# Merging the two indexer-score steps of each layer into one, with their dot products spread over three PSUM banks, and moving the first top-k rounds later

A Trainium2 kernel in raw Bass, reviewed for correctness before it was run.

## The reference

~~~python
import math
import jax, jax.numpy as jnp
from jax import lax
import numpy as np
D_MODEL = 1024
BATCH = 1
SEQ = 256
DEPTH = 2
CHUNK = 64
Q_BLOCK = 128
SPARSE_Q_BLOCK = 64
D_MIX = D_MODEL
D_A = D_MIX // 2
D_B = D_MIX - D_A
HEAD_DIM = 64
A_HEADS = D_A // HEAD_DIM
B_HEADS = D_B // (2 * HEAD_DIM)
B_VDIM = 2 * HEAD_DIM
IDX_HEADS = 4
IDX_DIM = 64
TOPK_MAX = 256
ROPE_THETA = 500000.0
ROT_DIM = HEAD_DIM // 4
EPS = 1e-6
D_PLE = 256
NEG_INF = -1e30
D_IN = 3 * D_A + IDX_HEADS * IDX_DIM + IDX_DIM + IDX_HEADS + D_A + 4 * D_B
kernel_name = "hybrid_dsa_diffattn_sandwich_ple"
def _rmsnorm(x, g):
    x32 = x.astype(jnp.float32)
    y = x32 * lax.rsqrt(jnp.mean(x32 * x32, axis=-1, keepdims=True) + EPS)
    return (y * g.astype(jnp.float32)).astype(x.dtype)
def _rope_tables(seq, dtype):
    pos = jnp.arange(seq, dtype=jnp.float32)
    inv = ROPE_THETA ** (-jnp.arange(0, ROT_DIM, 2, dtype=jnp.float32) / ROT_DIM)
    ang = pos[:, None] * inv[None, :]
    return jnp.cos(ang).astype(dtype), jnp.sin(ang).astype(dtype)
def _partial_rope(x, cos, sin):
    half = ROT_DIM // 2
    x1 = x[..., :half]
    x2 = x[..., half:ROT_DIM]
    c = cos[None, :, None, :]
    s = sin[None, :, None, :]
    return jnp.concatenate([x1 * c - x2 * s, x2 * c + x1 * s, x[..., ROT_DIM:]], axis=-1)
def _to_blocks(a, blk):
    b, s = a.shape[:2]
    return a.reshape((b, s // blk, blk) + a.shape[2:]).swapaxes(0, 1)
def _from_blocks(a):
    nb, b, blk = a.shape[:3]
    return a.swapaxes(0, 1).reshape((b, nb * blk) + a.shape[3:])
def _split_in(z):
    sizes = (D_A, D_A, D_A, IDX_HEADS * IDX_DIM, IDX_DIM, IDX_HEADS, D_A,
             B_HEADS * 2 * HEAD_DIM, B_HEADS * 2 * HEAD_DIM, B_HEADS * B_VDIM, D_B)
    offs = [int(o) for o in np.cumsum(sizes)[:-1]]
    return jnp.split(z, offs, axis=-1)
def _dsa_attention(q, k, v, qi, ki, wi, top_k):
    seq = q.shape[1]
    spos = jnp.arange(seq, dtype=jnp.int32)
    ki32 = ki.astype(jnp.float32)
    def block(args):
        qb, qib, wib, tpos = args
        limit = (tpos // CHUNK + 1) * CHUNK
        dots = jnp.einsum('bqhd,bsd->bqhs', qib.astype(jnp.float32), ki32) * (IDX_DIM ** -0.5)
        iscore = jnp.einsum('bqhs,bqh->bqs', jax.nn.relu(dots), wib.astype(jnp.float32))
        adm = spos[None, :] < limit[:, None]
        iscore = jnp.where(adm[None], iscore, -jnp.inf)
        _, idx = lax.top_k(iscore, top_k)
        valid = idx < limit[None, :, None]
        kg = jax.vmap(lambda kk, ii: kk[ii])(k, idx)
        vg = jax.vmap(lambda vv, ii: vv[ii])(v, idx)
        logits = jnp.einsum('bqhd,bqkhd->bhqk', qb, kg).astype(jnp.float32) * (HEAD_DIM ** -0.5)
        logits = jnp.where(valid[:, None], logits, NEG_INF)
        probs = jax.nn.softmax(logits, axis=-1).astype(v.dtype)
        return jnp.einsum('bhqk,bqkhd->bqhd', probs, vg)
    out = lax.map(block, (_to_blocks(q, SPARSE_Q_BLOCK), _to_blocks(qi, SPARSE_Q_BLOCK),
                          _to_blocks(wi, SPARSE_Q_BLOCK), spos.reshape(-1, SPARSE_Q_BLOCK)))
    out = _from_blocks(out)
    return out.reshape(out.shape[0], seq, -1)
def _diff_attention(q, k, v, lam, lam_init, sub_g):
    seq = q.shape[1]
    spos = jnp.arange(seq, dtype=jnp.int32)
    schunk = spos // CHUNK
    def block(args):
        qb, tpos = args
        allowed = schunk[None, :] <= (tpos // CHUNK)[:, None]
        logits = jnp.einsum('bqhcd,bshcd->bchqs', qb, k).astype(jnp.float32) * (HEAD_DIM ** -0.5)
        logits = jnp.where(allowed, logits, NEG_INF)
        probs = jax.nn.softmax(logits, axis=-1)
        attn = (probs[:, 0] - lam * probs[:, 1]).astype(v.dtype)
        return jnp.einsum('bhqs,bshe->bqhe', attn, v)
    out = _from_blocks(lax.map(block, (_to_blocks(q, Q_BLOCK), spos.reshape(-1, Q_BLOCK))))
    out = _rmsnorm(out, sub_g) * (1.0 - lam_init)
    return out.reshape(out.shape[0], seq, -1)
def setup_inputs(seed: int = 0) -> dict:
    key = jax.random.key(seed)
    ks = jax.random.split(key, 14)
    f32 = jnp.float32
    def nrm(k, shape, scale):
        return jax.random.normal(k, shape, f32) * scale
    return {
        "x": nrm(ks[0], (BATCH, SEQ, D_MODEL), 1.0),
        "p": nrm(ks[1], (DEPTH, BATCH, SEQ, D_PLE), 1.0),
        "pre_norm_g": 1.0 + nrm(ks[2], (DEPTH, D_MODEL), 0.02),
        "w_in": nrm(ks[3], (DEPTH, D_MODEL, D_IN), D_MODEL ** -0.5),
        "w_out": nrm(ks[4], (DEPTH, D_MIX, D_MODEL), D_MIX ** -0.5),
        "post_norm_g": 1.0 + nrm(ks[5], (DEPTH, D_MODEL), 0.02),
        "lambda_q1": nrm(ks[6], (DEPTH, HEAD_DIM), 0.1),
        "lambda_k1": nrm(ks[7], (DEPTH, HEAD_DIM), 0.1),
        "lambda_q2": nrm(ks[8], (DEPTH, HEAD_DIM), 0.1),
        "lambda_k2": nrm(ks[9], (DEPTH, HEAD_DIM), 0.1),
        "subln_g": 1.0 + nrm(ks[10], (DEPTH, B_VDIM), 0.02),
        "w_ple_gate": nrm(ks[11], (DEPTH, D_MODEL, D_MODEL), D_MODEL ** -0.5),
        "w_ple_proj": nrm(ks[12], (DEPTH, D_PLE, D_MODEL), D_PLE ** -0.5),
        "ple_norm_g": 1.0 + nrm(ks[13], (DEPTH, D_MODEL), 0.02),
    }
def reference(x, p, pre_norm_g, w_in, w_out, post_norm_g, lambda_q1, lambda_k1, lambda_q2,
              lambda_k2, subln_g, w_ple_gate, w_ple_proj, ple_norm_g):
    bsz, seq, _ = x.shape
    top_k = min(TOPK_MAX, seq // 4)
    cos, sin = _rope_tables(seq, x.dtype)
    for i in range(DEPTH):
        h = _rmsnorm(x, pre_norm_g[i])
        z = h @ w_in[i]
        qa, ka, va, qi, ki, wi, ga, qb, kb, vb, gb = _split_in(z)
        qa = _partial_rope(qa.reshape(bsz, seq, A_HEADS, HEAD_DIM), cos, sin)
        ka = _partial_rope(ka.reshape(bsz, seq, A_HEADS, HEAD_DIM), cos, sin)
        va = va.reshape(bsz, seq, A_HEADS, HEAD_DIM)
        qi = _partial_rope(qi.reshape(bsz, seq, IDX_HEADS, IDX_DIM), cos, sin)
        ki = _partial_rope(ki[:, :, None, :], cos, sin)[:, :, 0, :]
        wi = wi * (IDX_HEADS ** -0.5)
        oa = _dsa_attention(qa, ka, va, qi, ki, wi, top_k)
        qb = _partial_rope(qb.reshape(bsz, seq, B_HEADS * 2, HEAD_DIM), cos, sin).reshape(bsz, seq, B_HEADS, 2, HEAD_DIM)
        kb = _partial_rope(kb.reshape(bsz, seq, B_HEADS * 2, HEAD_DIM), cos, sin).reshape(bsz, seq, B_HEADS, 2, HEAD_DIM)
        vb = vb.reshape(bsz, seq, B_HEADS, B_VDIM)
        lam_init = 0.8 - 0.6 * math.exp(-0.3 * i)
        lam = (jnp.exp(jnp.sum(lambda_q1[i].astype(jnp.float32) * lambda_k1[i].astype(jnp.float32)))
               - jnp.exp(jnp.sum(lambda_q2[i].astype(jnp.float32) * lambda_k2[i].astype(jnp.float32)))
               + lam_init)
        ob = _diff_attention(qb, kb, vb, lam, lam_init, subln_g[i])
        y = jnp.concatenate([oa * jax.nn.silu(ga), ob * jax.nn.silu(gb)], axis=-1) @ w_out[i]
        x = x + _rmsnorm(y, post_norm_g[i])
        gate = jax.nn.sigmoid(x @ w_ple_gate[i])
        e = (p[i] @ w_ple_proj[i]) * gate
        x = x + _rmsnorm(e, ple_norm_g[i])
    return x
_drawn_inputs = setup_inputs
def setup_inputs(seed=0):
    import zlib
    import numpy as np
    out = dict(_drawn_inputs(seed))
    spreads = {}
    factors = {}
    for name, (base, spread) in spreads.items():
        noise = np.random.default_rng([zlib.crc32(name.encode()), seed]).standard_normal(out[name].shape)
        drawn = base * np.exp(spread * noise) if base else spread * noise
        out[name] = __import__('jax').numpy.asarray(drawn.astype(out[name].dtype))
    for name, factor in factors.items():
        out[name] = (out[name] * factor).astype(out[name].dtype)
    return out
~~~

## The kernel before

This version passed the check below.

Parts that the change does not touch are left out, as marked.

~~~python
import math
from contextlib import ExitStack
import concourse.bass as bass
from concourse import mybir
DEPTH, SEQ, D_MODEL, D_PLE = 2, 256, 1024, 256
P = 128
NB = SEQ // P
KT = D_MODEL // P
HEAD = 64
CHUNK = 64
TOPK = min(256, SEQ // 4)
D_HALF = D_MODEL // 2
A_HEADS, B_HEADS, IDX_HEADS = 8, 4, 4
ROT = HEAD // 4
EPS = 1e-6
NEG = -1e30
INADMISSIBLE = -1e38
TAKEN = -3e38
IDX_W = IDX_HEADS * HEAD + HEAD + IDX_HEADS
N = 512
_sizes = [D_HALF, D_HALF, D_HALF, IDX_HEADS * HEAD, HEAD, IDX_HEADS, D_HALF, D_HALF, D_HALF, D_HALF, D_HALF]
_off = [sum(_sizes[:i]) for i in range(len(_sizes))]
COL = dict(QA=_off[0], KA=_off[1], VA=_off[2], IDX=_off[3], GA=_off[6], QB=_off[7], KB=_off[8], VB=_off[9],
           GB=_off[10])
KU = 2
IN_CHUNKS = ["IDX", "QB", "KB", "VB", "QA", "KA", "VA", "GB", "GA"]
UNITS = [("PLE", n, 0, KU, N) for n in range(2)]
for _c in IN_CHUNKS:
    UNITS += [(_c, 0, k, KU, IDX_W if _c == "IDX" else N) for k in range(0, KT, KU)]
WO_K = [4, 6, 0, 2]
for _c in ("WO", "WG"):
    UNITS += [(_c, n, k, KU, N) for n in range(2) for k in (WO_K if _c == "WO" else range(0, KT, KU))]
U = len(UNITS)
FIRST = {}
for _i, _u in enumerate(UNITS):
    FIRST.setdefault(_u[0], _i)
FIRST_OF = {}
for _i, _u in enumerate(UNITS):
    FIRST_OF.setdefault((_u[0], _u[1]), _i)
LAST_OF = {(_u[0], _u[1]): _i for _i, _u in enumerate(UNITS)}
UQ = KT // KU
B0_ORDER = [("PLE", 0), ("PLE", 1)] + [(c, 0) for c in IN_CHUNKS] + [("WO", 0), ("WO", 1), ("WG", 0), ("WG", 1)]
RAW_SLOTS, SLOTS = 5, 10
START = [1, 2, 5, 8, 11, 11, 16, 17, 18, 19]
HOLD = 2
LEAD, PACE = 8, 1.75
WARM = 4, 8
UE = KU * N
PLACE = dict(
    TI=0,
    D=3,
    lam=4,
    QB=[4, 2],
    KB=[9, 12],
    QA=[25, 29],
    KA=[33, 37],
    S=[12, 15, 18, 35, 41, 43],
    E=[13, 16, 24, 37, 42, 44],
    R=[16, 16, 19, 19, 24, 24, 40, 43, 44, 44, 44, 45],
    PT=[19, 23, 26, 41, 42, 44, 45, 50, 51],
    PV=[20, 25, 28, 43, 50, 52],
    hv=[21, 27],
    hn=[23, 31],
    topk=[[0, 0, 2, 6, 6, 7, 10, 11], [12, 24, 24, 25, 26, 26, 27, 31]],
    y=[51, 52, 53])
def layer_steps(L):
    out = []
    def mms(chunk, order, side):
        for i, (u, b) in enumerate(order):
            out.append(("mm", FIRST[chunk] + u, b))
            out.extend(side.get(i, ()))
    both = [(u, b) for u in range(UQ) for b in range(NB)]
    one = lambda b, n=UQ: [(u, b) for u in range(n)]
    ple = [(n, b) for n in range(2) for b in range(NB)]
    t8 = lambda src, b: [("t8", src, b, 0), ("t8", src, b, 1)]
    y8 = lambda b, half: [("t8", "y", b, half)]
    if L == 0:
        out += [("pT", 0), ("pre", 0, 0)]
        mms("PLE", ple, {0: [("pre", 1, 0)], 2: t8("h", 0), 3: t8("h", 1)})
        mms("IDX", both, {})
        mms("QB", both, {3: [("TI", 0)], 5: [("D", 0)]})
    else:
        out += [("ple0", 1, 1, L - 1)]
        mms("PLE", ple, {0: t8("h", 0) + [("psq", 1, 1, L - 1), ("ple1", 1, L - 1)], 2: [("pre", 1, L)]})
        mms("IDX", one(0), {})
        mms("QB", one(0), {1: t8("h", 1)})
        mms("IDX", one(1), {})
        mms("QB", one(1), {1: [("TI", 0)], 3: [("D", 0)]})
    mid = [[] for _ in range(7 * len(both))]
    placed = [(PLACE["TI"], ("TI", 1)), (PLACE["D"], ("D", 1)), (PLACE["lam"], ("lam",))]
    for kind in ("S", "E", "R", "PT", "PV"):
        placed += [(i, (kind, n)) for n, i in enumerate(PLACE[kind])]
    for kind in ("hv", "hn"):
        placed += [(i, (kind, b)) for b, i in enumerate(PLACE[kind])]
    for chunk in ("QB", "KB", "QA", "KA"):
        placed += [(i, ("T", chunk, b)) for b, i in enumerate(PLACE[chunk])]
    for b in range(NB):
        placed += [(i, ("topk", b, r)) for r, i in enumerate(PLACE["topk"][b])]
    placed += [(PLACE["y"][0], ("t8", "y", 0, 1)), (PLACE["y"][1], ("t8", "y", 0, 0)), (PLACE["y"][2], ("ylo", 0))]
    rank = {"PV": 1, "PT": 2, "T": 3, "TI": 3, "D": 3.5, "S": 4, "E": 5, "hv": 6, "hn": 7, "R": 8, "topk": 9,
            "lam": 10, "t8": 11, "ylo": 12}
    for i, step in sorted(placed, key=lambda q: (q[0], rank[q[1][0]], q[1][1:])):
        mid[i].append(step)
    for c, chunk in enumerate(["KB", "VB", "QA", "KA", "VA", "GB"]):
        mms(chunk, both, dict(enumerate(mid[c * len(both):(c + 1) * len(both)])))
    mms("GA", one(0) + one(1), dict(enumerate(mid[6 * len(both):])))
    mixed = [(u, 0) for u in (0, 1, 2, 3, 4)] + [(u, 1) for u in (0, 1)] + [(u, 0) for u in (5, 6, 7)] \
        + [(u, 1) for u in (2, 3, 4, 5, 6, 7)]
    mms("WO", mixed, {0: y8(1, 1), 3: y8(1, 0), 4: [("ylo", 1), ("post0", 0, 0)], 10: [("post0", 0, 1)], 11: [("post1", 0), ("post0", 1, 0)],
                      14: t8("x", 0) + ([("pT", L + 1)] if L + 1 < DEPTH else [])})
    mms("WG", mixed, {0: [("post0", 1, 1)], 1: [("post1", 1)], 3: t8("x", 1), 4: [("ple0", 0, 0, L), ("psq", 0, 0, L)],
                      10: [("ple0", 0, 1, L), ("psq", 0, 1, L)], 11: [("ple1", 0, L), ("ple0", 1, 0, L)],
                      12: ([("pre", 0, L + 1)] if L + 1 < DEPTH else []) + [("psq", 1, 0, L)]})
    if L + 1 == DEPTH:
        out += [("ple0", 1, 1, L), ("psq", 1, 1, L), ("ple1", 1, L)]
    return out
def all_steps():
    steps = [(L, s) for L in range(DEPTH) for s in layer_steps(L)]
# ... lines 119 to 121 left out
    for i, pos in enumerate(pieces):
# ... lines 123 to 125 left out
        if L and u < 2 and i - first_use[L * U] < HOLD:
            held.add(i)
    latest = {}
    for g in reversed(range(DEPTH * U)):
# ... lines 130 to 145 left out
def build(nc, x, p, pre_norm_g, w_in, w_out, post_norm_g, lambda_q1, lambda_k1, lambda_q2, lambda_k2, subln_g,
          w_ple_gate, w_ple_proj, ple_norm_g, rope, out):
    fp32, f32r, bf16 = mybir.dt.float32, mybir.dt.float32r, mybir.dt.bfloat16
    ALU, ACT, AX = mybir.AluOpType, mybir.ActivationFunctionType, mybir.AxisListType
    STEPS, HIGH, LOW = all_steps()
    ctx = ExitStack()
    with ctx:
        def sb(name, shape, dt=fp32):
            return ctx.enter_context(nc.sbuf_tensor(name, shape, dt))
        def sem(name):
            return ctx.enter_context(nc.semaphore(name))
# ... lines 157 to 210 left out
        proj = [ctx.enter_context(nc.psum_tensor(f"proj{i}", [P, N], fp32)) for i in range(4)]
        sc = [ctx.enter_context(nc.psum_tensor(f"sc{i}", [P, N], fp32)) for i in range(2)]
        tr = ctx.enter_context(nc.psum_tensor("tr", [P, N], fp32))
        pv = ctx.enter_context(nc.psum_tensor("pv", [P, N], fp32))
# ... lines 215 to 246 left out
        def bank_of(chunk, n, b):
            if chunk == "PLE":
                return 2 * (1 - n) + b
            if chunk in ("WO", "WG"):
                return (2 if b == 0 else 0) + n
            return 2 * (IN_CHUNKS.index(chunk) % 2) + b
        def wait_sum(eng, L, chunk, n, b):
            if b == 0:
# ... lines 255 to 257 left out
        Z_ORDER = ["QB", "KB", "QA", "KA"]
        def z_view(chunk, b):
            half = Z_ORDER.index(chunk) % 2
            return work[:, b, half * N:(half + 1) * N]
        tr_steps = [s for s in layer_steps(0) if s[0] in ("TI", "T", "PT")]
        TRN = len(tr_steps)
        QK_WHOLE = [("QB", 0), ("QA", 0)]
        QK_SPLIT = [s[1:] for s in tr_steps if s[0] == "T" and s[1:] not in QK_WHOLE]
        def tr_index(L, s):
            return L * TRN + tr_steps.index(s) + 1
        def s_task(i):
            g, r = divmod(i, 6)
            if r < 2:
                return g, 0, list(range(r, 8, 2)), P
            q, odd = divmod(r - 2, 2)
            return g, 1, [4 * q + odd, 4 * q + odd + 2], SEQ
        def pt_task(n):
            if n < 3:
                si = [0, 2, 4][n]
                _, b, maps, keys = s_task(si)
                return 0, b, [(m // 2, kt, si, j * keys + kt * P)
                              for j, m in enumerate(maps) for kt in range(b + 1)]
            if n < 5:
                return 1, 0, [(h, 0, 6 + h % 2, h // 2 * P) for h in range(4 * (n - 3), 4 * (n - 2))]
            q, j = divmod(n - 5, 2)
            return 1, 1, [(4 * q + 2 * j + odd, kt, 8 + 2 * q + odd, j * SEQ + kt * P)
                          for kt in range(2) for odd in range(2)]
        PT_OF_S = {}
        for n_ in range(9):
            for _, _, s_, _ in pt_task(n_)[2]:
                PT_OF_S[s_] = n_
        PV_TASKS = [[0], [1], [2], [3, 4], [5, 6], [7, 8]]
        PV_OF_PT = {n: m for m, members in enumerate(PV_TASKS) for n in members}
        PV_GROUP = [(0, 0, [0]), (0, 1, [1, 2]), (1, 0, [3]), (1, 1, [4, 5])]
        T8_BASE = dict(h=0, y=4, x=8)
        def t8_index(kind, b, half):
            return T8_BASE[kind] + 2 * b + (1 - half if kind == "y" else half)
        block = ctx.enter_context(nc.Block())
        @block.sync
        def _(sp):
            def load_x(b):
                sp.dma_start(resid[:, b, :], x[0, b * P:(b + 1) * P, :]).then_inc(x_in[b], 16)
            sp.dma_start(p_raw[:, :, :], p[0, 0].rearrange("(b p) d -> p b d", p=P)).then_inc(p_in[0], 16)
            for g in range(DEPTH * U):
                L, u = divmod(g, U)
                chunk, n, k0, nk, cols = UNITS[u]
                if chunk == "PLE":
                    src = w_ple_proj[L, :, n * N:(n + 1) * N]
                elif chunk == "WO":
                    src = w_out[L, k0 * P:(k0 + nk) * P, n * N:(n + 1) * N]
                elif chunk == "WG":
                    src = w_ple_gate[L, k0 * P:(k0 + nk) * P, n * N:(n + 1) * N]
                else:
                    src = w_in[L, k0 * P:(k0 + nk) * P, COL[chunk]:COL[chunk] + cols]
                if g >= RAW_SLOTS:
                    sp.wait_ge(lo_done, g - RAW_SLOTS + 1)
                sp.dma_start(raw[:, g % RAW_SLOTS, 0:nk * cols].rearrange("p (k n) -> p k n", k=nk),
                             src.rearrange("(k p) n -> p k n", p=P)).then_inc(raw_in[g % RAW_SLOTS], 16)
                if g == 0:
# ... lines 317 to 322 left out
            for i in range(2 * NB):
                b, n = divmod(i, 2)
                sp.wait_ge(x2_done, (DEPTH - 1) * 4 + i + 1)
                sp.dma_start(out[0, b * P:(b + 1) * P, n * N:(n + 1) * N], resid[:, b, n * N:(n + 1) * N])\
# ... lines 327 to 329 left out
        def _(pool):
            chain = [0]
            def link(ins):
                chain[0] += 1
                ins.then_inc(pool_chain, 1)
                pool.wait_ge(pool_chain, chain[0])
            def bcast(vec):
                return vec.partition_broadcast(P)
            def load_p(L):
                pool.dma_start(p_raw[:, :, :], p[L, 0].rearrange("(b p) d -> p b d", p=P)).then_inc(p_in[L], 16)
# ... lines 340 to 350 left out
            def rope_rows(view, heads, b, done, value):
# ... lines 352 to 362 left out
                nc.gpsimd.tensor_tensor(view[:, :, 0:ROT], rot_a[:, 0:heads, :], rot_b[:, 0:heads, :],
                                        ALU.add).then_inc(done, 1)
            def inv_sqrt(i, L, b):
                pool.wait_ge(var_done[i], L * 2 + b + 1)
# ... lines 367 to 413 left out
        def _(act):
            def copy(dst, src, scale=1.0):
                return nc.scalar.activation(dst, src, ACT.Copy, scale=scale)
            def square_resid(L, b):
# ... lines 418 to 421 left out
            for pos, (L, s) in enumerate(STEPS):
# ... lines 423 to 429 left out
                if kind == "mm":
# ... lines 431 to 440 left out
                    elif chunk == "IDX":
                        nqk = 5 * HEAD
                        copy(z_idx[:, b, 0:nqk], ps[:, 0:nqk])
                        copy(z_idx[:, b, nqk:nqk + HEAD], ps[:, 4 * HEAD:nqk])
                        copy(w_idx[:, b, :], ps[:, nqk:nqk + IDX_HEADS], IDX_HEADS ** -0.5).then_inc(idx_out, 1)
                    elif chunk in Z_ORDER:
                        copy(z_view(chunk, b), ps[:, :]).then_inc(z_out, 1)
# ... lines 448 to 458 left out
                elif kind == "pT":
                    m = s[1]
                    act.wait_ge(ptr_done, m + 1)
                    copy(p_hi[:, :, :, :].rearrange("p b k t -> p (b k t)"), pv[:, :]).then_inc(p_hi_done, 1)
                elif kind == "pre":
                    b, M = s[1:]
# ... lines 465 to 469 left out
                elif kind == "t8":
# ... lines 471 to 475 left out
                    act.wait_ge(t8_done, L * 12 + i + 1)
                    copy(act_hi[:, s[2], 4 * s[3]:4 * s[3] + 4, :].rearrange("p k t -> p (k t)"),
                         sc[i % 2][:, :]).then_inc(at_hi, 1)
                elif kind == "TI":
                    b = s[1]
                    act.wait_ge(tr_done, tr_index(L, s))
                    copy(idxT[:, :, b * P:(b + 1) * P], tr[:, 0:3 * P].rearrange("p (j t) -> p j t", j=3))\
                        .then_inc(tr_out, 1)
                elif kind == "T":
                    chunk, b = s[1:]
                    act.wait_ge(tr_done, tr_index(L, s))
                    g, src = int(chunk[1] == "A"), tr[:, :].rearrange("p (j t) -> p j t", j=4)
                    if chunk[0] == "Q" and b == 0:
                        copy(qT[g][:, :, 0:P], src, HEAD ** -0.5).then_inc(tr_out, 1)
                    elif chunk[0] == "Q":
                        copy(q_hi[:, :, :], src, HEAD ** -0.5).then_inc(qk_hi_done, 1)
                    else:
                        if b == 0:
                            copy(kT[:, :, :], src)
                        copy(k_hi[:, :, b * P:(b + 1) * P], src).then_inc(qk_hi_done, 1)
                elif kind == "D":
                    b = s[1]
                    w = 2 * P * (b + 1)
                    for odd in range(2):
                        i = 2 * b + odd
                        act.wait_ge(dots_done, L * 4 + i + 1)
                        nc.scalar.activation(probs[:, i, 0:w], sc[odd][:, 0:w], ACT.Relu, scale=HEAD ** -0.5)\
                            .then_inc(relu_done, 1)
                elif kind == "E":
                    for i in (2 * s[1], 2 * s[1] + 1):
                        g, b, maps, keys = s_task(i)
                        act.wait_ge(max_done, L * 12 + i + 1)
                        for j, m in enumerate(maps):
                            last = nc.scalar.activation(probs[:, i % 4, j * keys:(j + 1) * keys],
                                                        probs[:, i % 4, j * keys:(j + 1) * keys], ACT.Exp,
                                                        bias=neg_max[:, i % 2, j:j + 1], scale=-1.0,
                                                        accum_out=row_sum[:, g, b, m:m + 1])
                        last.then_inc(exp_done, 1)
                elif kind == "PT":
                    n = s[1]
                    act.wait_ge(tr_done, tr_index(L, s))
                    if n >= 3:
                        act.wait_ge(pv_done, L * 6 + PV_OF_PT[n - 3] + 1)
                    copy(pT[:, n % 3, :, :].rearrange("p t q -> p (t q)"), tr[:, :]).then_inc(tr_out, 1)
                elif kind == "PV":
                    for g, b, members in PV_GROUP:
                        if g == 0 and s[1] == members[-1]:
                            act.wait_ge(pv_done, L * 6 + members[-1] + 1)
                            act.wait_ge(mix_done, L * 3 + (1 if b == 0 else 3))
                            for h in range(B_HEADS):
                                last = nc.scalar.activation(y_mix[0][b][:, h, :], pv[:, h * P:(h + 1) * P],
                                                            ACT.Square, scale=row_rec[:, 0, b, 2 * h:2 * h + 1],
                                                            accum_out=ssq_h[:, b, h:h + 1])
                            last.then_inc(sqh_done, 1)
                        elif g == 1 and s[1] == members[-1]:
                            act.wait_ge(pv_done, L * 6 + members[-1] + 1)
                            copy(y_mix[1][b], pv[:, :].rearrange("p (j t) -> p j t", j=4)).then_inc(pv_out, 1)
                elif kind == "post0":
                    b, n = s[1:]
# ... lines 535 to 537 left out
                    nc.scalar.activation(gate[:, n, :], proj[bank_of("WO", n, b)][:, :], ACT.Square,
                                         scale=D_MODEL ** -0.5, accum_out=ssq[:, 1, b, n:n + 1]).then_inc(sq_done[1], 1)
                elif kind == "ple0":
                    b, n, M = s[1:]
# ... lines 542 to 556 left out
        def _(dve):
            chain = [0]
            def link(ins):
                chain[0] += 1
                ins.then_inc(dve_chain, 1)
                dve.wait_ge(dve_chain, chain[0])
            def lambda_of(L):
                lam_init = 0.8 - 0.6 * math.exp(-0.3 * L)
                dve.wait_ge(small_in, 16 * 5 * (L + 1))
                link(nc.vector.tensor_tensor(lam_in[:, 0:2, :], lam_in[:, 0:2, :], lam_in[:, 2:4, :], ALU.mult))
                nc.vector.tensor_reduce(lam_s[:, :], lam_in[:, 0:2, :], AX.X, ALU.add).then_inc(lam_sum, 1)
                nc.vector.tensor_scalar(g_sub[:, :], g_sub[:, :], 1.0 - lam_init, None, ALU.mult)
                dve.wait_ge(lam_exp, L + 1)
                nc.vector.tensor_scalar(neg_lam[:, :], lam_e[:, 1:2], lam_e[:, 0:1], -lam_init, ALU.subtract, ALU.add)\
                    .then_inc(lam_done, 1)
            def add_eps(i, L, b, parts):
                dve.wait_ge(sq_done[i], parts * (L * 2 + b + 1))
                if parts == 2:
                    nc.vector.tensor_scalar(var[:, i, b:b + 1], ssq[:, i, b, 0:1], ssq[:, i, b, 1:2], EPS, ALU.add,
                                            ALU.add).then_inc(var_done[i], 1)
                else:
                    nc.vector.tensor_scalar(var[:, i, b:b + 1], ssq[:, i, b, 0:1], EPS, None, ALU.add)\
                        .then_inc(var_done[i], 1)
            for pos, (L, s) in enumerate(STEPS):
# ... lines 581 to 587 left out
                if kind == "mm":
# ... lines 589 to 603 left out
                    else:
                        dve.wait_ge(rec_done, L * 6 + (2 if b == 0 else 6))
                        heads = gate[:, b, :].rearrange("p (h d) -> p h d", d=HEAD)
                        nc.vector.tensor_tensor(heads, heads,
                                                row_rec[:, 1, b, :].unsqueeze(2).to_broadcast([P, A_HEADS, HEAD]),
                                                ALU.mult).then_inc(gate_done, 1)
                elif kind == "pT":
                    m = s[1]
                    dve.wait_ge(p_hi_done, m + 1)
                    nc.vector.tensor_tensor(p_lo[:, :, :, :].rearrange("p b k t -> p (b k t)"), pv[:, :],
                                            p_hi[:, :, :, :].rearrange("p b k t -> p (b k t)").bitcast(fp32),
                                            ALU.subtract).then_inc(p_lo_done, 1)
                elif kind == "pre":
# ... lines 617 to 620 left out
                    nc.vector.scalar_tensor_tensor(work[:, b, :], resid[:, b, :], rstd[:, 0, b:b + 1], g_norm[:, :],
                                                   ALU.mult, ALU.mult).then_inc(h_done, 1)
                elif kind == "t8":
                    i = t8_index(s[1], s[2], s[3])
                    if s[1] == "y" and s[3] == 0:
# ... lines 626 to 628 left out
                        nc.vector.tensor_tensor(y_mix[1][b], y_mix[1][b],
                                                sc[i % 2][:, :].rearrange("p (j t) -> p j t", j=4), ALU.mult)\
                            .then_inc(ya_done, 1)
                        continue
                    dve.wait_ge(at_hi, L * 12 + i + 1)
                    nc.vector.tensor_tensor(act_lo[:, s[2], 4 * s[3]:4 * s[3] + 4, :].rearrange("p k t -> p (k t)"),
                                            sc[i % 2][:, :],
                                            act_hi[:, s[2], 4 * s[3]:4 * s[3] + 4, :].rearrange("p k t -> p (k t)")
                                            .bitcast(fp32), ALU.subtract).then_inc(at_lo, 1)
                elif kind == "ylo":
                    b = s[1]
                    dve.wait_ge(at_hi, L * 12 + t8_index("y", b, 0) + 1)
                    nc.vector.tensor_tensor(act_lo[:, b, 0:4, :], y_mix[1][b], act_hi[:, b, 0:4, :].bitcast(fp32),
                                            ALU.subtract).then_inc(at_lo, 1)
                elif kind == "T" and s[1:] not in QK_WHOLE:
                    chunk, b = s[1:]
                    src = tr[:, :].rearrange("p (j t) -> p j t", j=4)
                    dve.wait_ge(qk_hi_done, L * 6 + QK_SPLIT.index(s[1:]) + 1)
                    if chunk[0] == "Q":
                        ins = nc.vector.scalar_tensor_tensor(q_lo[:, :, :], src, HEAD ** -0.5,
                                                             q_hi[:, :, :].bitcast(fp32), ALU.mult,
                                                             ALU.subtract)
                    else:
                        ins = nc.vector.tensor_tensor(k_lo[:, :, b * P:(b + 1) * P], src,
                                                      k_hi[:, :, b * P:(b + 1) * P].bitcast(fp32), ALU.subtract)
                    ins.then_inc(tr_out, 1)
                elif kind == "D":
                    b = s[1]
                    keys = (b + 1) * P
                    dve.wait_ge(relu_done, L * 4 + 2 * b + 2)
                    for h in range(IDX_HEADS):
                        r = probs[:, 2 * b + h % 2, (h // 2) * keys:(h // 2 + 1) * keys]
                        w = w_idx[:, b, h:h + 1]
                        if h == 0:
                            ins = nc.vector.tensor_scalar(score[b][:, :], r, w, None, ALU.mult)
                        else:
                            ins = nc.vector.scalar_tensor_tensor(score[b][:, :], r, w, score[b][:, :], ALU.mult,
                                                                 ALU.add)
                        if h + 1 < IDX_HEADS:
                            link(ins)
                    ins.then_inc(score_done, 1)
                elif kind == "topk":
                    b, r = s[1:]
                    keys = (b + 1) * P
                    if r == 0:
                        dve.wait_ge(score_done, L * 2 + b + 1)
                        link(nc.vector.memset(score[b][0:CHUNK, keys - CHUNK:keys], INADMISSIBLE))
                    link(nc.vector.max(top8[:, :], score[b][:, :]))
                    link(nc.vector.match_replace(score[b][:, :], top8[:, :], score[b][:, :], TAKEN))
                    if r == TOPK // 8 - 1:
                        nc.vector.tensor_scalar(sel_mask[b][:, :], score[b][:, :], TAKEN, NEG, ALU.is_gt, ALU.mult)\
                            .then_inc(mask_done, 1)
                elif kind == "S":
                    for i in (2 * s[1], 2 * s[1] + 1):
                        g, b, maps, keys = s_task(i)
                        dve.wait_ge(s_done, L * 12 + i + 1)
                        if L * 12 + i >= 2:
                            dve.wait_ge(exp_done, L * 12 + i - 1)
                        if i < 4:
                            dve.wait_ge(score_done, L * 2 + i // 2 + 1)
                        elif i - 4 in PT_OF_S:
                            dve.wait_ge(tr_done, tr_index(L, ("PT", PT_OF_S[i - 4])))
                        else:
                            dve.wait_ge(mix_done, L * 3 + (i - 4) // 2 + 1)
# ... lines 693 to 695 left out
                        else:
                            mask = causal[:, SEQ - keys:SEQ]
                        for j in range(len(maps)):
                            ins = nc.vector.tensor_tensor_reduce(
                                out=probs[:, i % 4, j * keys:(j + 1) * keys], in0=sc[i % 2][:, j * keys:(j + 1) * keys],
                                in1=mask, scale=-1.0, scalar=-TAKEN, op0=ALU.add, op1=ALU.min,
                                accum_out=neg_max[:, i % 2, j:j + 1])
                        ins.then_inc(max_done, 1)
                elif kind == "R":
                    i = s[1]
                    g, b, maps, keys = s_task(i)
                    dve.wait_ge(exp_done, L * 12 + i + 1)
                    own = slice(maps[0], maps[-1] + 1, 2)
                    rec = nc.vector.reciprocal(row_rec[:, g, b, own], row_sum[:, g, b, own])
                    if g == 0 and i % 2:
                        link(rec)
                        if L * 3 + i // 2:
                            dve.wait_ge(mix_done, L * 3 + i // 2)
# ... lines 714 to 718 left out
                        for j in range(len(maps)):
                            p1 = probs[:, (i - 1) % 4, j * keys:(j + 1) * keys]
                            p2 = probs[:, i % 4, j * keys:(j + 1) * keys]
                            ins = nc.vector.scalar_tensor_tensor(p1, p2, mix_c[:, j:j + 1], p1, ALU.mult, ALU.add)
                        ins.then_inc(mix_done, 1)
                    elif g == 1:
                        rec.then_inc(rec_done, 1)
# ... lines 726 to 730 left out
                elif kind == "hn":
# ... lines 732 to 736 left out
                    for h in range(B_HEADS):
                        ins = nc.vector.scalar_tensor_tensor(
                            y_mix[0][b][:, h, :], pv[:, h * P:(h + 1) * P],
                            scale_h[:, b, h:h + 1], g_sub[:, :], ALU.mult, ALU.mult)
                    ins.then_inc(pv_out, 1)
                elif kind == "lam":
                    lambda_of(L)
                elif kind == "post0":
# ... lines 745 to 750 left out
                    nc.vector.tensor_tensor(work[:, b, n * N:(n + 1) * N], proj[bank_of("WO", n, b)][:, :],
                                            g_norm[:, n * N:(n + 1) * N], ALU.mult).then_inc(wo_scaled, 1)
                elif kind == "post1":
                    b = s[1]
                    dve.wait_ge(rstd_done[1], L * 2 + b + 1)
                    dve.wait_ge(wo_scaled, L * 4 + 2 * b + 2)
                    nc.vector.scalar_tensor_tensor(resid[:, b, :], work[:, b, :], rstd[:, 1, b:b + 1], resid[:, b, :],
                                                   ALU.mult, ALU.add).then_inc(x1_done, 1)
                elif kind == "ple0":
                    b, n, M = s[1:]
                    half = work[:, b, n * N:(n + 1) * N]
                    dve.wait_ge(wg_sig, M * 4 + 2 * b + n + 1)
                    nc.vector.tensor_tensor(half, half, emb[:, b, n * N:(n + 1) * N], ALU.mult).then_inc(e_done, 1)
                    dve.wait_ge(e_done, M * 4 + 2 * b + n + 1)
                    dve.wait_ge(gple_in, 16 * (M + 1))
                    link(nc.vector.tensor_tensor(e_g[b][:, n * N:(n + 1) * N], half, g_ple[:, n * N:(n + 1) * N],
                                                 ALU.mult))
                elif kind == "ple1":
# ... lines 769 to 771 left out
                    for n in range(2):
                        cols = slice(n * N, (n + 1) * N)
                        nc.vector.scalar_tensor_tensor(resid[:, b, cols], e_g[b][:, cols], rstd[:, 2, b:b + 1],
                                                       resid[:, b, cols], ALU.mult, ALU.add).then_inc(x2_done, 1)
        @block.tensor
        def _(pe):
# ... lines 778 to 804 left out
            def wait_tr(L, s):
                i = tr_index(L, s)
                if i > 1:
                    pe.wait_ge(tr_out, i - 1)
            pe.wait_ge(const_done, 2)
            for i in range(WARM[0]):
                nc.tensor.matmul(sc[0][:, 0:P], ident[:, :], ident[:, :], start=True, stop=True)
            for pos, (L, s) in enumerate(STEPS):
                kind = s[0]
                if kind == "mm":
# ... lines 815 to 825 left out
                    else:
                        src = "y" if chunk == "WO" else "x" if chunk == "WG" else "h"
                        pe.wait_ge(at_lo, L * 12 + t8_index(src, b, k0 // 4) + 1)
                        src_hi, src_lo = act_hi, act_lo
                    for k in range(nk):
# ... lines 831 to 853 left out
                elif kind == "t8":
# ... lines 855 to 867 left out
                    elif L * 12 + i >= 2:
                        pe.wait_ge(at_lo, L * 12 + i - 1)
                    for j in range(4):
                        k = 4 * half + j
# ... lines 872 to 875 left out
                        else:
                            tile = resid[:, b, k * P:(k + 1) * P]
                        last = nc.tensor.transpose(sc[i % 2][:, j * P:(j + 1) * P], tile, ident[:, :])
                    last.then_inc(t8_done, 1)
                elif kind == "TI":
                    b = s[1]
                    wait_tr(L, s)
                    pe.wait_ge(rope_idx, L * 2 + b + 1)
                    for j in range(3):
                        last = nc.tensor.transpose(tr[:, j * P:(j + 1) * P], z_idx[:, b, j * P:(j + 1) * P],
                                                   ident[:, :])
                    last.then_inc(tr_done, 1)
                elif kind == "T":
                    chunk, b = s[1:]
                    wait_tr(L, s)
                    pe.wait_ge(rope_z, L * 8 + Z_ORDER.index(chunk) * 2 + b + 1)
                    z = z_view(chunk, b)
                    for j in range(4):
                        last = nc.tensor.transpose(tr[:, j * P:(j + 1) * P], z[:, j * P:(j + 1) * P], ident[:, :])
                    last.then_inc(tr_done, 1)
                elif kind == "D":
                    b = s[1]
                    keys = (b + 1) * P
                    pe.wait_ge(tr_out, tr_index(L, ("TI", b)))
                    if b == 0:
                        pe.wait_ge(at_lo, L * 12 + 4)
                    else:
                        pe.wait_ge(relu_done, L * 4 + 2)
                    for j in range(2):
                        for odd in range(2):
                            rows = slice(odd * HEAD, (odd + 1) * HEAD)
                            ins = nc.tensor.matmul(sc[odd][:, j * keys:(j + 1) * keys],
                                                   idxT[rows, j, b * P:(b + 1) * P], idxT[rows, 2, 0:keys],
                                                   start=True, stop=True)
                            if j == 1:
                                ins.then_inc(dots_done, 1)
                elif kind == "S":
                    g, b, _, keys = s_task(2 * s[1])
                    n_maps = N // keys
                    keys_from = ("KB" if g == 0 else "KA", b)
                    if b == 0:
                        pe.wait_ge(qk_hi_done, L * 6 + QK_SPLIT.index(keys_from) + 1)
                    else:
                        pe.wait_ge(tr_out, tr_index(L, ("T",) + keys_from))
                    if s[1] == 0:
                        pe.wait_ge(relu_done, L * 4 + 4)
                    else:
                        pe.wait_ge(max_done, L * 12 + 2 * s[1])
                    for j in range(n_maps):
                        for part in range(1 if b == 0 else 3):
                            for odd in range(2):
                                m = s_task(2 * s[1] + odd)[2][j]
                                rows = slice(odd * HEAD, (odd + 1) * HEAD)
                                if b == 0:
                                    q, k = qT[g][rows, m // 2, 0:P], kT[rows, m // 2, :]
                                else:
                                    q = (q_lo if part == 2 else q_hi)[rows, m // 2, :]
                                    k = (k_lo if part == 1 else k_hi)[rows, m // 2, :]
                                end = part == (0 if b == 0 else 2)
                                ins = nc.tensor.matmul(sc[odd][:, j * keys:(j + 1) * keys], q, k, start=(part == 0),
                                                       stop=end)
                                if end and j == n_maps - 1:
                                    ins.then_inc(s_done, 1)
                elif kind == "PT":
                    n = s[1]
# ... lines 941 to 946 left out
                    for j, (h, kt, si, col) in enumerate(tiles):
                        last = nc.tensor.transpose(tr[:, j * P:(j + 1) * P], probs[:, si % 4, col:col + P],
                                                   ident[:, :])
                    last.then_inc(tr_done, 1)
                elif kind == "PV":
# ... lines 952 to 956 left out
                    for gi, (_, _, members) in enumerate(PV_GROUP):
                        if gi and m == members[0]:
                            pe.wait_ge(pv_out, L * 4 + gi)
                    pe.wait_ge(tr_out, tr_index(L, ("PT", PV_TASKS[m][-1])))
                    for n, j, (h, kt, si, col) in [(n, j, tile) for n in PV_TASKS[m]
                                                   for j, tile in enumerate(pt_task(n)[2])]:
# ... lines 963 to 972 left out
_INS = ["x", "p", "pre_norm_g", "w_in", "w_out", "post_norm_g", "lambda_q1", "lambda_k1", "lambda_q2", "lambda_k2",
        "subln_g", "w_ple_gate", "w_ple_proj", "ple_norm_g"]
def kernel(**inputs):
# ... lines 976 to 981 left out
    for name in _INS:
        a = _np.ascontiguousarray(inputs[name])
        arrays[f"in_{name}_dram"] = a
        args.append(nc.dram_tensor(f"in_{name}_dram", a.shape, _mybir.dt.from_np(a.dtype), kind="ExternalInput").ap())
# ... lines 986 to 990 left out
    args.append(nc.dram_tensor("rope_dram", table.shape, _mybir.dt.float32, kind="ExternalInput").ap())
    args.append(nc.dram_tensor("out_0_dram", (1, SEQ, D_MODEL), _mybir.dt.float32, kind="ExternalOutput").ap())
# ... lines 993 to 996 left out
~~~

## The change

The indexer dot products for both query blocks are now issued in one "D" step instead of two. Block 0's products go into the `pv` bank, which is idle at that point, and block 1's go into `sc[0]` and `sc[1]`, so the tensor engine no longer waits for block 0's Relu before starting block 1. ScalarE then applies four Relus and VectorE builds both score tiles in a row. The first top-k rounds move to slot 4 and later, after the scores exist.

~~~diff
--- before.py
+++ after.py
@@ -60,9 +60,9 @@
     PT=[19, 23, 26, 41, 42, 44, 45, 50, 51],
     PV=[20, 25, 28, 43, 50, 52],
     hv=[21, 27],
     hn=[23, 31],
-    topk=[[0, 0, 2, 6, 6, 7, 10, 11], [12, 24, 24, 25, 26, 26, 27, 31]],
+    topk=[[4, 4, 5, 6, 6, 7, 10, 11], [12, 24, 24, 25, 26, 26, 27, 31]],
     y=[51, 52, 53])
 def layer_steps(L):
     out = []
     def mms(chunk, order, side):
@@ -77,18 +77,18 @@
     if L == 0:
         out += [("pT", 0), ("pre", 0, 0)]
         mms("PLE", ple, {0: [("pre", 1, 0)], 2: t8("h", 0), 3: t8("h", 1)})
         mms("IDX", both, {})
-        mms("QB", both, {3: [("TI", 0)], 5: [("D", 0)]})
+        mms("QB", both, {3: [("TI", 0)]})
     else:
         out += [("ple0", 1, 1, L - 1)]
         mms("PLE", ple, {0: t8("h", 0) + [("psq", 1, 1, L - 1), ("ple1", 1, L - 1)], 2: [("pre", 1, L)]})
         mms("IDX", one(0), {})
         mms("QB", one(0), {1: t8("h", 1)})
         mms("IDX", one(1), {})
-        mms("QB", one(1), {1: [("TI", 0)], 3: [("D", 0)]})
+        mms("QB", one(1), {1: [("TI", 0)]})
     mid = [[] for _ in range(7 * len(both))]
-    placed = [(PLACE["TI"], ("TI", 1)), (PLACE["D"], ("D", 1)), (PLACE["lam"], ("lam",))]
+    placed = [(PLACE["TI"], ("TI", 1)), (PLACE["D"], ("D",)), (PLACE["lam"], ("lam",))]
     for kind in ("S", "E", "R", "PT", "PV"):
         placed += [(i, (kind, n)) for n, i in enumerate(PLACE[kind])]
     for kind in ("hv", "hn"):
         placed += [(i, (kind, b)) for b, i in enumerate(PLACE[kind])]
@@ -291,8 +291,10 @@
         PV_GROUP = [(0, 0, [0]), (0, 1, [1, 2]), (1, 0, [3]), (1, 1, [4, 5])]
         T8_BASE = dict(h=0, y=4, x=8)
         def t8_index(kind, b, half):
             return T8_BASE[kind] + 2 * b + (1 - half if kind == "y" else half)
+        def dots_of(b, odd):
+            return pv[:, odd * 2 * P:(odd + 1) * 2 * P] if b == 0 else sc[odd][:, :]
         block = ctx.enter_context(nc.Block())
         @block.sync
         def _(sp):
             def load_x(b):
@@ -493,14 +495,13 @@
                         if b == 0:
                             copy(kT[:, :, :], src)
                         copy(k_hi[:, :, b * P:(b + 1) * P], src).then_inc(qk_hi_done, 1)
                 elif kind == "D":
-                    b = s[1]
-                    w = 2 * P * (b + 1)
-                    for odd in range(2):
-                        i = 2 * b + odd
+                    for i in range(4):
+                        b, odd = divmod(i, 2)
+                        w = 2 * P * (b + 1)
                         act.wait_ge(dots_done, L * 4 + i + 1)
-                        nc.scalar.activation(probs[:, i, 0:w], sc[odd][:, 0:w], ACT.Relu, scale=HEAD ** -0.5)\
+                        nc.scalar.activation(probs[:, i, 0:w], dots_of(b, odd), ACT.Relu, scale=HEAD ** -0.5)\
                             .then_inc(relu_done, 1)
                 elif kind == "E":
                     for i in (2 * s[1], 2 * s[1] + 1):
                         g, b, maps, keys = s_task(i)
@@ -652,22 +653,22 @@
                         ins = nc.vector.tensor_tensor(k_lo[:, :, b * P:(b + 1) * P], src,
                                                       k_hi[:, :, b * P:(b + 1) * P].bitcast(fp32), ALU.subtract)
                     ins.then_inc(tr_out, 1)
                 elif kind == "D":
-                    b = s[1]
-                    keys = (b + 1) * P
-                    dve.wait_ge(relu_done, L * 4 + 2 * b + 2)
-                    for h in range(IDX_HEADS):
-                        r = probs[:, 2 * b + h % 2, (h // 2) * keys:(h // 2 + 1) * keys]
-                        w = w_idx[:, b, h:h + 1]
-                        if h == 0:
-                            ins = nc.vector.tensor_scalar(score[b][:, :], r, w, None, ALU.mult)
-                        else:
-                            ins = nc.vector.scalar_tensor_tensor(score[b][:, :], r, w, score[b][:, :], ALU.mult,
-                                                                 ALU.add)
-                        if h + 1 < IDX_HEADS:
-                            link(ins)
-                    ins.then_inc(score_done, 1)
+                    for b in range(NB):
+                        keys = (b + 1) * P
+                        dve.wait_ge(relu_done, L * 4 + 2 * b + 2)
+                        for h in range(IDX_HEADS):
+                            r = probs[:, 2 * b + h % 2, (h // 2) * keys:(h // 2 + 1) * keys]
+                            w = w_idx[:, b, h:h + 1]
+                            if h == 0:
+                                ins = nc.vector.tensor_scalar(score[b][:, :], r, w, None, ALU.mult)
+                            else:
+                                ins = nc.vector.scalar_tensor_tensor(score[b][:, :], r, w, score[b][:, :], ALU.mult,
+                                                                     ALU.add)
+                            if h + 1 < IDX_HEADS:
+                                link(ins)
+                        ins.then_inc(score_done, 1)
                 elif kind == "topk":
                     b, r = s[1:]
                     keys = (b + 1) * P
                     if r == 0:
@@ -893,23 +894,20 @@
                     for j in range(4):
                         last = nc.tensor.transpose(tr[:, j * P:(j + 1) * P], z[:, j * P:(j + 1) * P], ident[:, :])
                     last.then_inc(tr_done, 1)
                 elif kind == "D":
-                    b = s[1]
-                    keys = (b + 1) * P
-                    pe.wait_ge(tr_out, tr_index(L, ("TI", b)))
-                    if b == 0:
-                        pe.wait_ge(at_lo, L * 12 + 4)
-                    else:
-                        pe.wait_ge(relu_done, L * 4 + 2)
-                    for j in range(2):
-                        for odd in range(2):
-                            rows = slice(odd * HEAD, (odd + 1) * HEAD)
-                            ins = nc.tensor.matmul(sc[odd][:, j * keys:(j + 1) * keys],
-                                                   idxT[rows, j, b * P:(b + 1) * P], idxT[rows, 2, 0:keys],
-                                                   start=True, stop=True)
-                            if j == 1:
-                                ins.then_inc(dots_done, 1)
+                    pe.wait_ge(tr_out, tr_index(L, ("TI", 1)))
+                    pe.wait_ge(at_lo, L * 12 + 4)
+                    for b in range(NB):
+                        keys = (b + 1) * P
+                        for j in range(2):
+                            for odd in range(2):
+                                rows = slice(odd * HEAD, (odd + 1) * HEAD)
+                                ins = nc.tensor.matmul(dots_of(b, odd)[:, j * keys:(j + 1) * keys],
+                                                       idxT[rows, j, b * P:(b + 1) * P], idxT[rows, 2, 0:keys],
+                                                       start=True, stop=True)
+                                if j == 1:
+                                    ins.then_inc(dots_done, 1)
                 elif kind == "S":
                     g, b, _, keys = s_task(2 * s[1])
                     n_maps = N // keys
                     keys_from = ("KB" if g == 0 else "KA", b)
~~~

## The check

The check is the build for the chip, then a run in the instruction-level simulator with its race detector on. The run must end, and the outputs must be finite and agree with the reference within bounds. The ways it can end:

A. it passes
B. a data race: two accesses to the same memory (SBUF, PSUM or DRAM) that nothing orders, a PSUM bank conflict among them
C. a semaphore race: a wait that different increments can meet, or an increment or clear that is not ordered with a wait and can change what the wait sees
D. deadlock or hang: instructions wait on each other for ever, whether the build finds the cycle, the simulator stops, or the run times out
E. NaN or inf turns up in an output or on the way
F. wrong values: finite, but they differ from the reference by more than the check allows
G. a read of memory that was never written or still holds another tile's data, or an access out of bounds
H. the build refuses the kernel: no space, an operand or instruction that the hardware rules do not allow, or a check of the builder such as low-precision accumulation
I. the chip stops the program with an error

## The review, before the run

**Step list.** `("D",)` is placed at slot 3. The sort key takes `q[1][1:]`, which is `()` here and harmless. `tr_steps` keeps only TI, T and PT, so `tr_index` is unchanged. Top-k block 0 now starts at slot 4, after D, with its rounds still in order.

**Counts.** PE adds four to `dots_done` per layer, in the order (b0,odd0), (b0,odd1), (b1,odd0), (b1,odd1). ScalarE waits for `L * 4 + i + 1` in the same order. `relu_done` gains four. VectorE waits for `L*4+2` and then `L*4+4`, and `S` step 0 waits for `L*4+4`. `score_done` gains two. These match in both layers.

**Deadlock.** PE waits for TI 1's `tr_out`, produced at slot 0, and for `at_lo` `L*12+4`, produced by the h transposes. Neither depends on D. VectorE blocks at slot 3, where it already blocked for D(1).

**Earlier users of `pv`.** `pT` fills `pv`, ScalarE copies it and VectorE subtracts from it. VectorE's `pT` step precedes the h `t8` steps in program order, so `at_lo >= L*12+4` covers that read. Safe.

**Later users of `pv`.** The first PV task is at slot 20, after S step 0 at slot 12, which waits for all four Relus. Safe.

**`sc`.** Block 1 writes it after the last h `act_lo` subtraction has read it, through the same `at_lo` wait. S waits for the Relus. Safe.

**`probs`, `idxT`, `w_idx`.** The four `probs` slots are distinct. Their previous-layer readers on PE come before D in PE order. `w_idx` is written by ScalarE before the Relus that VectorE waits on. Safe.

**Shapes and written bits.** Block 0's view is 256 wide and `w` is 256. Block 1's view is 512 wide and `w` is 512. Each matmul is a complete group with `start=True, stop=True`, so clearing the bank's bits loses no partial sum. Values should be right if accesses do not collide.

**Least trusted: `dots_of(0, odd)`.** Both parities now share one 2 KiB bank: odd 0 uses columns 0:256 of `pv` and odd 1 uses columns 256:512. The PE order for block 0 is:

1. j0/odd0 writes 0:128.
2. j0/odd1 writes 256:384.
3. j1/odd0 writes 128:256 and raises `dots_done` to `L*4+1`.
4. j1/odd1 writes 384:512 and raises it to `L*4+2`.

ScalarE waits only for `L*4+1` before its first Relu reads `pv[:, 0:256]`. Matmul 4 has no ordering against that read, so PE can be writing the bank while ScalarE reads it, on all 128 partitions. The columns are disjoint, but the Trainium skill's PSUM page says collisions go by bank and quadrant, disjoint columns included.

The old code was safe with the same increments because each parity had its own bank: a Relu on `sc[0]` could overlap a write to `sc[1]`. The signalling per parity was kept while the bank per parity was dropped. Waiting for `L*4+2` before the first block-0 Relu would close this engine-to-engine case.

A second exposure is on PE itself. `rows = slice(odd * HEAD, ...)` puts the parities on different row tiles, and the Trainium skill's PSUM page says two row tiles writing one bank and quadrant also collide. Before the change they wrote different banks.

The remaining uncertainty is whether the detector works by bank or by byte. By byte, the ranges are disjoint and the run would pass. The visible remainder of the kernel completes a whole bank before another engine reads it, so it gives no example of such overlap being tolerated.

Chances: A 29%, B 62%, C 1%, D 2%, E 1%, F 2%, G 1%, H 1%, I 1%.

Forecast: B

## The result

The version failed with a data race.

~~~text
PsumBankConflict: PSUM bank conflict (core 0): PE WRITE(pv) and the earlier PE WRITE(pv) both use PSUM bank 7, partitions 0-31, and nothing orders them: the earlier instruction is PE instruction #187 and engine PE is only synchronized with PE instructions through #164. PSUM collision: two Tensor Engine matmuls from different row tiles (stationary operands at SBUF partitions 0 and 64, tiling mode 64x128) write the same PSUM bank quadrant (partitions 0-127 and 0-127) without ordering. The PE array runs different row tiles of one tiling mode concurrently; on trn2 this is NRT error 1004 (PSUM_COLLISION) at 4 or more fp32 columns per matmul and silently wrong sums at 1-2 columns. Order the two with a semaphore wait, or put them on different banks. (neuron-cc's scheduler fences such pairs, in a pass concourse does not run; Tile serializes the accesses to each PSUM bank.)
Prior Instruction I-2460 :  PE Matmult wait:S[at_lo]>=4 out=[dt.float32@pv_set:[[512, 128], [1, 128]]] in=[dt.float32@pT_set+512:[[1536, 64], [1, 128]], dt.float32@pT_set:[[1536, 64], [1, 128]]] start_tensor_calc=True stop_tensor_calc=True tile_size=(64, 128) tile_position=(0, 0) 
Current Instruction I-2461 :  PE Matmult out=[dt.float32@pv_set+256:[[512, 128], [1, 128]]] in=[dt.float32@pT_set+98816:[[1536, 64], [1, 128]], dt.float32@pT_set+98304:[[1536, 64], [1, 128]]] start_tensor_calc=True stop_tensor_calc=True tile_size=(64, 128) tile_position=(64, 0) 
  Fi
~~~

## The repair

A later version passed the same check. Against the failing version:

~~~diff
--- before.py
+++ after.py
@@ -42,32 +42,32 @@
 B0_ORDER = [("PLE", 0), ("PLE", 1)] + [(c, 0) for c in IN_CHUNKS] + [("WO", 0), ("WO", 1), ("WG", 0), ("WG", 1)]
 RAW_SLOTS, SLOTS = 5, 10
 START = [1, 2, 5, 8, 11, 11, 16, 17, 18, 19]
 HOLD = 2
 LEAD, PACE = 8, 1.75
 WARM = 4, 8
 UE = KU * N
 PLACE = dict(
     TI=0,
-    D=3,
+    D=4,
     lam=4,
-    QB=[4, 2],
+    QB=[6, 2],
     KB=[9, 12],
     QA=[25, 29],
     KA=[33, 37],
     S=[12, 15, 18, 35, 41, 43],
     E=[13, 16, 24, 37, 42, 44],
     R=[16, 16, 19, 19, 24, 24, 40, 43, 44, 44, 44, 45],
     PT=[19, 23, 26, 41, 42, 44, 45, 50, 51],
     PV=[20, 25, 28, 43, 50, 52],
     hv=[21, 27],
     hn=[23, 31],
-    topk=[[4, 4, 5, 6, 6, 7, 10, 11], [12, 24, 24, 25, 26, 26, 27, 31]],
+    topk=[[5, 5, 6, 6, 6, 7, 10, 11], [12, 24, 24, 25, 26, 26, 27, 31]],
     y=[51, 52, 53])
 def layer_steps(L):
     out = []
     def mms(chunk, order, side):
         for i, (u, b) in enumerate(order):
             out.append(("mm", FIRST[chunk] + u, b))
             out.extend(side.get(i, ()))
     both = [(u, b) for u in range(UQ) for b in range(NB)]
     one = lambda b, n=UQ: [(u, b) for u in range(n)]
@@ -287,19 +287,19 @@
             for _, _, s_, _ in pt_task(n_)[2]:
                 PT_OF_S[s_] = n_
         PV_TASKS = [[0], [1], [2], [3, 4], [5, 6], [7, 8]]
         PV_OF_PT = {n: m for m, members in enumerate(PV_TASKS) for n in members}
         PV_GROUP = [(0, 0, [0]), (0, 1, [1, 2]), (1, 0, [3]), (1, 1, [4, 5])]
         T8_BASE = dict(h=0, y=4, x=8)
         def t8_index(kind, b, half):
             return T8_BASE[kind] + 2 * b + (1 - half if kind == "y" else half)
         def dots_of(b, odd):
-            return pv[:, odd * 2 * P:(odd + 1) * 2 * P] if b == 0 else sc[odd][:, :]
+            return [tr, pv][odd][:, 0:2 * P] if b == 0 else sc[odd][:, :]
         block = ctx.enter_context(nc.Block())
         @block.sync
         def _(sp):
             def load_x(b):
                 sp.dma_start(resid[:, b, :], x[0, b * P:(b + 1) * P, :]).then_inc(x_in[b], 16)
             sp.dma_start(p_raw[:, :, :], p[0, 0].rearrange("(b p) d -> p b d", p=P)).then_inc(p_in[0], 16)
             for g in range(DEPTH * U):
                 L, u = divmod(g, U)
                 chunk, n, k0, nk, cols = UNITS[u]
@@ -883,25 +883,27 @@
                     wait_tr(L, s)
                     pe.wait_ge(rope_idx, L * 2 + b + 1)
                     for j in range(3):
                         last = nc.tensor.transpose(tr[:, j * P:(j + 1) * P], z_idx[:, b, j * P:(j + 1) * P],
                                                    ident[:, :])
                     last.then_inc(tr_done, 1)
                 elif kind == "T":
                     chunk, b = s[1:]
                     wait_tr(L, s)
+                    if s[1:] == ("QB", 0):
+                        pe.wait_ge(relu_done, L * 4 + 2)
                     pe.wait_ge(rope_z, L * 8 + Z_ORDER.index(chunk) * 2 + b + 1)
                     z = z_view(chunk, b)
                     for j in range(4):
                         last = nc.tensor.transpose(tr[:, j * P:(j + 1) * P], z[:, j * P:(j + 1) * P], ident[:, :])
                     last.then_inc(tr_done, 1)
                 elif kind == "D":
-                    pe.wait_ge(tr_out, tr_index(L, ("TI", 1)))
+                    pe.wait_ge(tr_out, tr_index(L, ("T", "QB", 1)))
                     pe.wait_ge(at_lo, L * 12 + 4)
                     for b in range(NB):
                         keys = (b + 1) * P
                         for j in range(2):
                             for odd in range(2):
                                 rows = slice(odd * HEAD, (odd + 1) * HEAD)
                                 ins = nc.tensor.matmul(dots_of(b, odd)[:, j * keys:(j + 1) * keys],
                                                        idxT[rows, j, b * P:(b + 1) * P], idxT[rows, 2, 0:keys],
                                                        start=True, stop=True)
~~~

## Which parts matter

Each of these was run through the same check:

- the repair without its part at lines 51 to 53 (from `D=3,`) of the failing version: passed the check
- the repair without its part at lines 64 to 64 (from `topk=[[4, 4, 5, 6, 6, 7, 10, 11], [12, 24, 24, 25, 26, 26, 27, 31]],`) of the failing version: passed the check
- only the part of the repair at lines 296 to 296 (from `return pv[:, odd * 2 * P:(odd + 1) * 2 * P] if b == 0 else sc[odd][:, `) of the failing version: failed with a data race ("PsumBankConflict: PSUM bank conflict (core 0): Activation READ(tr) and the earlier PE WRITE(tr) both use PSUM bank 6, partitions 0-31, and nothing orders them: the earlier instruction is PE instruction #189 and engine Activation is only synchronized with PE instructions through #180. Two engines may not access one 2048-byte PSUM bank within the same 32-partition quadrant at the same time, reads included and whether or not their bytes overlap (here partitions 0-127 on PE and 0-127 on Activation): the bank is one single-ported RAM per partition and the har")
- the repair without its part at lines 892 to 892 (from `pe.wait_ge(rope_z, L * 8 + Z_ORDER.index(chunk) * 2 + b + 1)`) of the failing version: failed with a data race ("PsumBankConflict: PSUM bank conflict (core 0): PE WRITE(tr) and the earlier Activation READ(tr) both use PSUM bank 6, partitions 0-31, and nothing orders them: the earlier instruction is Activation instruction #41 and engine PE is only synchronized with Activation instructions through #39. Two engines may not access one 2048-byte PSUM bank within the same 32-partition quadrant at the same time, reads included and whether or not their bytes overlap (here partitions 0-127 on Activation and 0-127 on PE): the bank is one single-ported RAM per partition and t")
- the repair without its part at lines 898 to 898 (from `pe.wait_ge(tr_out, tr_index(L, ("TI", 1)))`) of the failing version: failed with a data race ("PsumBankConflict: PSUM bank conflict (core 0): Activation READ(tr) and the earlier PE WRITE(tr) both use PSUM bank 6, partitions 0-31, and nothing orders them: the earlier instruction is PE instruction #195 and engine Activation is only synchronized with PE instructions through #180. Two engines may not access one 2048-byte PSUM bank within the same 32-partition quadrant at the same time, reads included and whether or not their bytes overlap (here partitions 0-127 on PE and 0-127 on Activation): the bank is one single-ported RAM per partition and the har")
- only the part of the repair at lines 51 to 53 (from `D=3,`) of the failing version: failed with a data race, as before

## Why

The fault is in `dots_of`. For block 0 it returns `pv[:, odd * 2 * P:(odd + 1) * 2 * P]`, so both parities write halves of one PSUM bank. In the D step the operands come from `rows = slice(odd * HEAD, (odd + 1) * HEAD)`, so odd 0 uses SBUF partitions 0 to 63 and odd 1 uses 64 to 127. Those are two row tiles of the PE array.

The loops run `b`, then `j`, then `odd`. The first matmul of the first layer's D is b0/j0/odd0, and it writes `pv` columns 0 to 127. The second is b0/j0/odd1, and it writes columns 256 to 383. These are the two instructions in the message: one carries `wait:S[at_lo]>=4` and `tile_position=(0, 0)`, the other writes `pv_set+256` at `tile_position=(64, 0)`. No wait stands between them, and per the tool the PE runs different row tiles of one tiling mode concurrently. Disjoint columns do not help, because the rule goes by bank and quadrant.

The old code issued the same pairs of row tiles, but into `sc[odd]`, one bank per parity. The change kept the row tiles and dropped the separate banks for block 0.

A second exposure follows from the same line. ScalarE's first Relu waits for `dots_done` at `L * 4 + 1`, which the third matmul raises, while the fourth may still be writing the same bank. The run stopped on the PE pair, so no run shows this one.

The cure is `[tr, pv][odd][:, 0:2 * P]`. Each parity has its own bank again, and the last write to a bank raises the count its Relu waits for. This removes the conflict rather than hiding it. It cannot stand alone, because `tr` also carries the transposes:

- With only that line the check failed on an Activation read of `tr` against an earlier PE write. `("T", "QB", 1)` sits at slot 2, just before D, and D waited only for `("TI", 1)`, so D could overwrite `tr` while that transpose was still being copied out. The new wait on `tr_index(L, ("T", "QB", 1))` holds D until VectorE's `q_lo` instruction has finished, and that instruction itself waits for ScalarE's `q_hi` copy. The repair without this wait failed in the same way.
- After D, the transposes of `("T", "QB", 0)` write `tr` again. `wait_tr` counts only `tr_out`, which the Relus do not raise. The added `pe.wait_ge(relu_done, L * 4 + 2)` covers that read. Without it the check failed on a PE write of `tr` against an earlier Activation read.

Neither slot change by itself is needed for the pass. The repair passed without its `D=4`, `QB=[6, 2]` part, and passed without its `topk` part. The `D` and `QB` slot part alone failed as before. Leaving both out together was not run.

These three edits therefore belong together: the bank choice and the two waits. The tool does not name the exact ScalarE instructions in the partial runs; linking them to the `q_hi` copy and the first block-0 Relu is read from the code. Whether keeping both parities in `pv` with semaphore waits between the matmuls would pass was not run.

## On a chip

It would do harm on a chip. The Trainium skill's PSUM page reports that two TensorE writes from different row tiles of one tiling mode into one bank and quadrant raise error 1004 at four or more fp32 columns per matmul, and these matmuls write 128 columns each.

## The review in hindsight

The letter was right, and the deciding step was noticing that "Both parities now share one 2 KiB bank". Both consequences were named, including the one the tool reported: `rows` "puts the parities on different row tiles".

The place called least trusted, `dots_of(0, odd)`, holds the fault. Of its two exposures the review put ScalarE's Relu against the fourth matmul first, while the PE pair that the tool reported came as "A second exposure". The review's own list of the PE order shows that matmuls 1 and 2 already collide, before any `dots_done` increment lets ScalarE start. The wait it offered for the first Relu would leave that pair in place, though the review did limit it to the "engine-to-engine case".

The remaining doubt, "whether the detector works by bank or by byte", was settled by the tool: it goes by bank and quadrant.

## What to carry to other kernels

When matmul outputs move to other PSUM banks, list for each bank the SBUF start partitions of the operands that write it. Half-height operands at partitions 0 and 64 are different row tiles, and within one tiling mode program order on PE does not keep their writes to one bank and quadrant apart, even at disjoint columns. When a bank is borrowed from another use, find the last reader before the loan and the first writer after it, and check that a wait covers each. A semaphore chain that counts only the bank's usual users does not see the borrower.
